# A change to a kernel

A Trainium2 kernel in raw Bass. Each change is traced through the code before it is run; then its result is given, and at the end why.

## The inputs

From the reference program:

~~~python
D_MODEL = 1024
BATCH = 1
SEQ = 256
DEPTH = 4
DEC_BATCH = 1
DEC_SEQ = 64
PAST_LEN = 128
CHUNK = 64
N_MIXERS = 3
N_A = (DEPTH + 2) // 3
N_B = (DEPTH + 1) // 3
N_C = DEPTH // 3
NORM_EPS = 1e-6
ROPE_THETA = 500000.0
Q_BLOCK = 128
A_HEADS = 16
A_HEAD_DIM = 64
A_KV_HEADS = 2
A_ROT = A_HEAD_DIM // 4
IDX_HEADS = 8
IDX_DIM = 64
IDX_ROT = IDX_DIM // 4
TOPK_MAX = 256
A_O_Q = A_HEADS * A_HEAD_DIM
A_O_K = A_O_Q + A_KV_HEADS * A_HEAD_DIM
A_O_V = A_O_K + A_KV_HEADS * A_HEAD_DIM
A_O_QI = A_O_V + IDX_HEADS * IDX_DIM
A_O_KI = A_O_QI + IDX_DIM
A_IN = A_O_KI + IDX_HEADS
B_HEAD_DIM = 64
B_HEADS = D_MODEL // B_HEAD_DIM
B_DECAY_LORA = 64
B_ICL_LORA = 64
B_GATE_LORA = 128
B_GN_EPS = 64e-5
C_HEADS = 16
C_NOPE = 64
C_ROPE = 32
C_V = 64
C_Q_RANK = 512
C_KV_RANK = 256
C_IN = C_Q_RANK + C_KV_RANK + C_ROPE
D_FF = 2816
CONV_W = 3
kernel_name = 'hybrid_dsa_rwkv7_mla_convffn_step'
F32 = jnp.float32
~~~

The reference program's inputs, by name, type and shape:

~~~text
x_prompt: float32 [1, 256, 1024]
x_sample: float32 [1, 64, 1024]
cache_a_k: float32 [2, 1, 128, 2, 64]
cache_a_v: float32 [2, 1, 128, 2, 64]
cache_a_idx: float32 [2, 1, 128, 64]
state_b_wkv: float32 [1, 1, 16, 64, 64]
state_b_shift: float32 [1, 1, 1024]
cache_c_latent: float32 [1, 1, 128, 256]
cache_c_rope: float32 [1, 1, 128, 32]
state_ffn_conv: float32 [4, 1, 2, 5632]
n_mix: float32 [4, 1024]
n_ffn: float32 [4, 1024]
n_final: float32 [1024]
a_w_in: float32 [2, 1024, 1864]
a_w_out: float32 [2, 1024, 1024]
b_mu: float32 [1, 6, 1024]
b_w_rkv: float32 [1, 3, 1024, 1024]
b_w0: float32 [1, 1024]
b_w1: float32 [1, 1024, 64]
b_w2: float32 [1, 64, 1024]
b_a0: float32 [1, 1024]
b_a1: float32 [1, 1024, 64]
b_a2: float32 [1, 64, 1024]
b_g1: float32 [1, 1024, 128]
b_g2: float32 [1, 128, 1024]
b_k_k: float32 [1, 1024]
b_k_a: float32 [1, 1024]
b_r_k: float32 [1, 16, 64]
b_ln_w: float32 [1, 1024]
b_ln_b: float32 [1, 1024]
b_w_out: float32 [1, 1024, 1024]
c_w_in: float32 [1, 1024, 800]
c_g_q: float32 [1, 512]
c_g_kv: float32 [1, 256]
c_w_uq: float32 [1, 512, 1536]
c_w_ukv: float32 [1, 256, 2048]
c_w_out: float32 [1, 1024, 1024]
f_w_up: float32 [4, 1024, 5632]
f_w_conv: float32 [4, 3, 5632]
f_b_conv: float32 [4, 5632]
f_w_down: float32 [4, 2816, 1024]
~~~

## The kernel

This version passes the check below. Parts that the changes do not touch are left out, as marked.

~~~python
from contextlib import ExitStack
import numpy as np
import concourse.bass as bass
from concourse import mybir
F32 = mybir.dt.float32
F32R = mybir.dt.float32r
ALU = mybir.AluOpType
ACT = mybir.ActivationFunctionType
D, KD = 1024, 8
SEQ, DEC, PAST = 256, 64, 128
T = DEC + SEQ
KEYS = PAST + T
# ... lines 13 to 16 left out
PAIRS = 8
# ... lines 18 to 21 left out
A_SCALE, I_SCALE, C_SCALE = 64 ** -0.5, 512 ** -0.5, 96 ** -0.5
DECAY = -float(np.exp(np.float32(-0.5)))
VECS = [("f_w_conv", 4 * 3 * 44), ("f_b_conv", 4 * 44), ("state_ffn_conv", 4 * 2 * 44), ("n_mix", 32), ("n_ffn", 32),
# ... lines 25 to 111 left out
SWAP_A = list(range(8, 16)) + list(range(8)) + list(range(16, 32))
SWAP_C = list(range(16, 32)) + list(range(16))
def vectors(inputs):
    rows = np.concatenate([inputs[name].reshape(-1, 128) for name, _ in VECS])
# ... lines 116 to 119 left out
        self.layer = None
UNITS = ((0, 128), (128, 384), (384, 512), (512, 768), (768, 960))
def build(nc, i_, o_):
    slabs, first_slab = [], {}
    def begin(key):
        first_slab[key] = len(slabs)
# ... lines 126 to 132 left out
    for layer in range(DEPTH):
        mixer, inst = layer % 3, layer // 3
# ... lines 135 to 181 left out
    with ExitStack() as ctx:
# ... lines 183 to 194 left out
        def sem(name):
            return ctx.enter_context(nc.semaphore(name))
        xT = sb("xT", [128, KD, T])
# ... lines 198 to 204 left out
        XH = sb("XH", [128, KD, T], F32R)
        XL = sb("XL", [128, KD, T], F32R)
# ... lines 207 to 227 left out
        def C(name, rows=128):
# ... lines 229 to 243 left out
        OH = take("OH", [128, KD, T], F32R)
        OL = take("OL", [128, KD, T], F32R)
# ... lines 246 to 248 left out
        sums = take("sums", [128, 3, 8])
# ... lines 250 to 258 left out
        KIT = take("KIT", [128, KEYS])
        QIT = take("QIT", [128, 4, T])
# ... lines 261 to 269 left out
        relu = take("relu", [128, 2, 576])
# ... lines 271 to 280 left out
        QD = take("QD", [128, PAIRS, T])
        cosr = take("cosr", [128, T])
        sinr = take("sinr", [128, T])
# ... lines 284 to 342 left out
        psum = [ctx.enter_context(nc.psum_tensor(f"bank{b}", [128, 512], F32)) for b in range(8)]
        w_raw = [sem("w_raw0"), sem("w_raw1")]
        (w_hi, w_lo, mm_done, con_in, con_rest, vec_in, x_in, cache_in, stored) = map(
            sem, "w_hi w_lo mm_done con_in con_rest vec_in x_in cache_in stored".split())
        (xt_ready, x_done, sq_done, ssq_done, ms_done, rms_done, xn_done) = map(
            sem, "xt_ready x_done sq_done ssq_done ms_done rms_done xn_done".split())
        (u_evac, c2_done, hist_done, ust_done, ffn_step, silu_done, g_done, ust_turned, ust_copied) = map(
            sem, "u_evac c2_done hist_done ust_done ffn_step silu_done g_done ust_turned ust_copied".split())
        (tile_evac, perm_done, cos_done, rope_done, turned, turned_in, rows_out, dots_done, relu_done, score_done,
         mask_done, mask_copied, picked) = map(sem, ("tile_evac perm_done cos_done rope_done turned turned_in rows_out dots_done "
                                             "relu_done score_done mask_done mask_copied picked").split())
        (qk_done, max_done, exp_done, prob_done, pt_turned, pt_act, pt_dve, pv_done, oh_done, ol_done) = map(
            sem, "qk_done max_done exp_done prob_done pt_turned pt_act pt_dve pv_done oh_done ol_done".split())
        rows_turned = sem("rows_turned")
        (swap_done, dve_c, act_c, pool_c, pads_set, y_turned, y_copied, xh_done, rstd_done, u_raw, cosr_done, rows_scaled) = map(
            sem, "swap_done dve_c act_c pool_c pads_set y_turned y_copied xh_done rstd_done u_raw cosr_done rows_scaled".split())
        NORMS = [("in", 8)]
        for layer in range(DEPTH):
            if layer % 3 == 2:
                NORMS += [("ckv", 2), ("cq", 4)]
            NORMS += [("mid", 8), ("end", 8)]
        norm_base = np.cumsum([0] + [n for _, n in NORMS]).tolist()
        norm_of, k_ = {}, 1
        for layer in range(DEPTH):
            norm_of[layer, "mix"] = k_ - 1
# ... lines 368 to 386 left out
        for layer in range(DEPTH):
# ... lines 388 to 391 left out
        (mix_done, rkv_evac, lora_in, lora_mid, lora_act, lora_out, lora_evac, shift_set, shift_turned, shift_out) = map(
            sem, "mix_done rkv_evac lora_in lora_mid lora_act lora_out lora_evac shift_set shift_turned shift_out".split())
        (mx_done, lora_mix, mix_raw, mix_hi, cc_done, decay_done, kk_sq, hs_done, hs_root, hs_inv, fanned, kk_used, gain_done, keys_done, bonus_in, bonus_out) = map(
            sem, "mx_done lora_mix mix_raw mix_hi cc_done decay_done kk_sq hs_done hs_root hs_inv fanned kk_used gain_done keys_done bonus_in bonus_out".split())
        (state_in, rec_begun, rec_pe, rec_act, rec_dve, kb_done, p0_done, iqt_done, y_sq, y_var, y_root, y_normed, y_parts) = map(
            sem, "state_in rec_begun rec_pe rec_act rec_dve kb_done p0_done iqt_done y_sq y_var y_root y_normed y_parts".split())
        state_stored, gate_done = sem("state_stored"), sem("gate_done")
        row_ms, row_rms, row_scale, y_scaled, y_sample_scaled, y_tail_scaled, y_stored = map(
            sem, "row_ms row_rms row_scale y_scaled y_sample_scaled y_tail_scaled y_stored".split())
        (placed, cqn_done, lat_parts, mla_turned, mla_cached, kc_rope, latf_done) = map(
            sem, "placed cqn_done lat_parts mla_turned mla_cached kc_rope latf_done".split())
# ... lines 403 to 435 left out
            if name in ON_DVE:
                eng.wait_ge(rec_dve, DVE_AT[name, c])
            else:
                eng.wait_ge(rec_act, ACT_AT[name, c])
        def over_pairs(name):
# ... lines 441 to 449 stand in the diff
        def _(sp):
            early = FIRST_CONSTS
            sp.dma_start(con[:, 0:early], i_["const"][:, 0:early]).then_inc(con_in, 16)
            xs, xp = i_["x_sample"][0], i_["x_prompt"][0]
            sp.dma_start(xin[0:64, 0, :], xs).then_inc(x_in, 16)
# ... lines 455 to 461 left out
            def wait_free(n):
                if not isinstance(n, int) or n >= 2:
                    sp.wait_ge(w_hi, n - 1)
                    sp.wait_ge(w_lo, n - 1)
            def low_rank_weights():
                sp.wait_ge(x_done, 8 * xs_of[norm_of[1, "mix"]] + 8)
# ... lines 468 to 504 left out
        R0, E0, Q0, ROWS_BEFORE = {}, {}, {}, {}
        r_, e_, q_, w_ = 0, 0, 0, 0
        for layer in range(DEPTH):
# ... lines 508 to 519 left out
        def _(pool):
# ... lines 521 to 538 left out
            def split_lo(n, first, end):
                pool.wait_ge(w_hi, n + 1)
                pool.wait_ge(w_lo, n)
                w_ = slabs[n].kt * slabs[n].w // 4
                for part in range(first, end):
                    c_ = slice(w_ * part, w_ * part + w_)
                    ins = pool.tensor_tensor(lo[n % 2][:, c_], raw[n % 2][:, c_], hi[n % 2][:, c_].bitcast(F32), ALU.subtract)
                if end == 4:
                    ins.then_inc(w_lo, 1)
# ... lines 548 to 550 left out
            def rope_cos(q, t_count, cos, rows=128):
                pool.wait_ge(tile_evac, t_count)
                if q >= 2:
                    pool.wait_ge(rope_done, q - 1)
                pool.tensor_tensor(qcos[0:rows, q % 2, :], qraw[0:rows, q % 2, :], cos, ALU.mult).then_inc(cos_done, 1)
            def rope_sum(q, sin, dst, rows=128):
                c_, s_ = qcos[0:rows, q % 2, :], qsin[0:rows, q % 2, :]
                pool.wait_ge(swap_done, q + 1)
                chain(pool.tensor_tensor(s_, s_, sin, ALU.mult))
                pool.wait_ge(cos_done, q + 1)
                pool.tensor_tensor(dst, c_, s_, ALU.add).then_inc(rope_done, 1)
# ... lines 562 to 593 left out
            def pool_rwkv(layer):
# ... lines 595 to 624 left out
                pool.wait_ge(mm_done, done_after[s0 + 11])
# ... lines 626 to 643 left out
            def pool_mla(layer):
                E, Rb, Q = E0[layer], R0[layer], Q0[layer]
                pool.wait_ge(x_done, 8 * xs_of[norm_of[layer, "mix"]] + 8)
# ... lines 647 to 651 left out
                pool.wait_ge(tile_evac, E + 3)
                pool.tensor_tensor(qcos[0:96, Rb % 2, :], qraw[0:96, Rb % 2, :], C("cos_c", 96), ALU.mult).then_inc(cos_done, 1)
                squares(norm_of[layer, "cq"], 4)
                pool.wait_ge(ssq_done, norm_base[norm_of[layer, "cq"] + 1])
                pool.wait_ge(rope_done, Rb + 1)
# ... lines 657 to 659 left out
                for z, (c, n_) in enumerate(TILES):
                    pool.wait_ge(rows_out, ROWS_BEFORE[layer] + z + 1)
# ... lines 662 to 664 left out
                for h in range(16):
                    if h >= 4:
                        pool.wait_ge(qk_done, Q + h // 2 - 1)
                    rope(Rb + 1 + h, E + 31 + h + 1, C("cos_c", 96), C("sin_c", 96), QT[0:96, (h // 2) % 2, h % 2, :], 96)
            for layer in range(DEPTH):
                mixer, inst = layer % 3, layer // 3
                if mixer == 0:
                    if inst:
                        pool.wait_ge(x_done, 8 * xs_of[norm_of[layer, "mix"]] + 8)
                    for dup in range(2):
                        for g in range(2):
                            pool.dma_start(ck[:, g, dup, :], i_["cache_a_k"][inst, 0, :, g, :]).then_inc(cache_in, 16)
                        pool.dma_start(ci[:, dup, :], i_["cache_a_idx"][inst, 0]).then_inc(cache_in, 16)
                    pool.dma_start(Vc[:, :], i_["cache_a_v"][inst, 0].rearrange("p g d -> p (g d)")).then_inc(cache_in, 16)
                    pool.wait_ge(rstd_done, norm_of[layer, "mix"] + 1)
                    pool.wait_ge(con_rest, 16)
                    pool.tensor_tensor(cosr[:, :], C("cos_a"), rstd[:, :], ALU.mult)
                    pool.tensor_tensor(sinr[:, :], C("sin_a"), rstd[:, :], ALU.mult).then_inc(cosr_done, 1)
                    pool.wait_ge(cosr_done, inst + 1)
                    new = slice(PAST, KEYS)
                    dsts = [KT[:, 0, new], KT[:, 1, new], KIT[:, new], QIT[:, 0, :], QIT[:, 1, :], QIT[:, 2, :], QIT[:, 3, :]]
                    for r_, t_ in enumerate(A_ROPE[:9 - 2]):
                        rope(R0[layer] + r_, E0[layer] + t_ + 1, cosr[:, :], sinr[:, :], dsts[r_])
                    for z, (c, n_) in enumerate(TILES):
                        pool.wait_ge(rows_out, ROWS_BEFORE[layer] + z + 1)
                        if z == 0:
                            dst = [o_[q][inst, 0] for q in ("a_k_sample", "a_v_sample", "a_idx_sample")]
                        else:
                            dst = [o_[q][inst, 0, 128 * (z - 1):128 * z] for q in ("a_k_prompt", "a_v_prompt", "a_idx_prompt")]
# ... lines 694 to 709 stand in the diff
                    squares(norm_of[layer, "ffn"])
                else:
                    pool_mla(layer)
                    squares(norm_of[layer, "ffn"])
                ffn(layer)
                pool.wait_ge(ust_copied, layer + 1)
# ... lines 716 to 721 left out
        def _(pe):
            ident, ones = C("ident"), C("ones")
            def ready(n):
                pe.wait_ge(w_lo, n + 1)
            def parts(n):
                s = slabs[n]
                return (t[n % 2][:, 0:s.kt * s.w].rearrange("p (k w) -> p k w", w=s.w) for t in (hi, lo))
            def product(out, n, c0, xh, xl, m=128, start=True, stop=True, before=None, first=0, end=None):
                wh, wl = parts(n)
                kt = slabs[n].kt
                for k in range(first, end or kt):
                    if before:
                        before(k)
                    a, b = wh[:, k, c0:c0 + m], wl[:, k, c0:c0 + m]
                    pe.matmul(out, a, xh(k), start=(start and k == 0), stop=False)
                    pe.matmul(out, a, xl(k), start=False, stop=False)
                    last = pe.matmul(out, b, xh(k), start=False, stop=(stop and k == kt - 1))
                if end is None:
                    last.then_inc(mm_done, 1)
# ... lines 741 to 750 left out
            for k in range(KD):
                if k >= 4:
                    pe.wait_ge(x_done, k - 3)
# ... lines 754 to 756 left out
            def qk(q, qt, kt_of, kdim):
                if q:
                    pe.wait_ge(max_done, q)
# ... lines 760 to 779 left out
            def values(q, vals):
                pe.wait_ge(pt_act, q + 1)
                pe.wait_ge(pt_dve, q + 1)
                if q:
                    pe.wait_ge(ol_done, q)
# ... lines 785 to 791 left out
                for e in range(2):
                    vc = vals(e)[0]
                    pe.matmul(outs[e][:, 0:64], vc, PT[:, 384 + 64 * e:448 + 64 * e], start=True, stop=False, skip_group_check=True)
                for e in range(2):
                    vs = vals(e)[1]
# ... lines 797 to 809 stand in the diff
                for m in range(KD):
# ... lines 811 to 820 stand in the diff
                wait()
                for m in range(KD):
                    n = s0 + m // 2
                    if m % 2 == 0:
                        ready(n)
                    if m >= 2:
                        pe.wait_ge(x_done, xb + m - 1)
                    product(psum[4 + m % 2][:, 0:T], n, 128 * (m % 2), xh, xl)
            def ffn(layer):
                F0 = NF * layer
                u0, d0 = first_slab[layer, "up"], first_slab[layer, "down"]
                jn = norm_of[layer, "ffn"]
                def up(f, n, j, first, before=None):
                    pe.wait_ge(w_lo, f + (u0 + 1))
                    if not first:
                        pe.wait_ge(u_raw, f + (F0 - 1))
                    for h in range(2):
                        product(psum[2 * j + h][:, 0:T], n, 128 * h, lambda k: XH[:, k, :], lambda k: XL[:, k, :],
                                before=before if h == 0 else None)
# ... lines 840 to 846 left out
                xb = 8 * xs_of[norm_next(layer)]
# ... lines 848 to 860 left out
                def down(m, j):
                    for half in range(2):
                        if half == 0:
                            pe.wait_ge(x_done, m + (xb - 1))
# ... lines 865 to 899 left out
            def dsa(layer):
                inst, s0, jn = layer // 3, first_slab[layer, "mix"], norm_of[layer, "mix"]
                E, Rb, Q = E0[layer], R0[layer], Q0[layer]
                slab_of = [0, 0, 0, 1, 1, 2, 2, 3, 3] + [4 + j // 2 for j in range(8)]
                col_of = [0, 128, 136, 0, 128, 0, 128, 0, 128] + [128 * (j % 2) for j in range(8)]
                def project(t):
                    n = s0 + slab_of[t]
                    ready(n)
                    if t >= 2:
                        pe.wait_ge(tile_evac, E + t - 1)
                    product(psum[q_bank(t)][:, 0:T], n, col_of[t], lambda k: XH[:, k, :],
                            lambda k: XL[:, k, :], before=x_ready(jn) if t == 0 else None)
                    if t == 0:
                        mean_square(jn)
                for t in range(9):
                    project(t)
# ... lines 916 to 918 left out
                turn(psum[3][:, 256:384], ci[:, :, :].rearrange("p u d -> p (u d)")).then_inc(turned, 1)
                pe.wait_ge(rope_done, Rb + 3)
                pe.wait_ge(rows_scaled, inst + 1)
                for z, (c, n_) in enumerate(TILES):
                    b = psum[(6, 7, 4)[z]]
                    for g in range(2):
                        turn(b[0:n_, 64 * g:64 * g + 64], KT[0:64, g, PAST + c:PAST + c + n_])
                    turn(b[0:n_, 128:256], VTf[:, c:c + n_])
                    turn(b[0:n_, 256:320], KIT[0:64, PAST + c:PAST + c + n_])
                    turn(b[0:n_, 320:448], WIf[:, c:c + n_]).then_inc(rows_turned, 1)
# ... lines 929 to 966 stand in the diff
                pe.wait_ge(lora_in, 96)
                for z in range(2):
                    for a in range(3):
                        r_ = (slice(0, 64), slice(64, 128), slice(0, 128))[a]
                        c_ = (slice(0, 64), slice(64, 128), slice(128, 256))[a]
                        for k in range(4 * z, 4 * z + 4):
# ... lines 973 to 1008 left out
                for i in range(24):
# ... lines 1010 to 1014 left out
                    product(psum[i % 2][:, 0:T], n, 128 * (i % 2), lambda k: xh[:, k, :], lambda k: xl[:, k, :],
                            before=(lambda k: pe.wait_ge(mix_done, KD * j + k + 1)) if i % 8 == 0 else None)
# ... lines 1017 to 1196 left out
            def pe_mla(layer):
                s0, jn = first_slab[layer, "mix"], norm_of[layer, "mix"]
                E, Rb, Q = E0[layer], R0[layer], Q0[layer]
                def rows_turn():
                    pe.wait_ge(latf_done, 2)
                    pe.wait_ge(rope_done, Rb + 1)
# ... lines 1203 to 1209 left out
                for t in range(7):
                    n = s0 + (0 if t < 3 else 1 + (t - 3) // 2)
                    ready(n)
                    if t >= 2:
                        pe.wait_ge(tile_evac, E + t - 1)
# ... lines 1215 to 1218 left out
                    if t == 3:
                        pe.wait_ge(tile_evac, E + 3)
                        kpe = qraw[:, Rb % 2, :]
                        pe.matmul(psum[3][0:96, 0:T], C("place"), kpe, start=True, stop=True)
                        pe.matmul(psum[1][0:96, 0:T], C("place_rot"), kpe, start=True, stop=True).then_inc(perm_done, 1)
# ... lines 1224 to 1230 left out
                for j in range(2):
                    n = s0 + 3 + j
                    ready(n)
                    wh, wl = parts(n)
                    for st, c in enumerate((0, 128, 192, 320)):
                        e_ = 7 + 12 * j + st
                        pe.wait_ge(tile_evac, E + e_ - 1)
# ... lines 1238 to 1243 left out
                        last.then_inc(mm_done, 1)
                        if j == 0 and st == 2:
                            rows_turn()
                            pe.wait_ge(rows_out, ROWS_BEFORE[layer] + 1)
                            mean_square(norm_of[layer, "cq"])
                    for h in range(8):
                        e_ = 11 + 12 * j + h
                        pe.wait_ge(tile_evac, E + e_ - 1)
                        product(psum[0 if e_ % 2 == 0 else 2][:, 0:KEYS], n, 128 * h, lambda k: LATH[:, k, :], lambda k: LATL[:, k, :])
                def project(h):
                    n = s0 + 5 + h // 4
                    ready(n)
                    pe.wait_ge(tile_evac, E + 31 + max(h - 1, 0))
                    if h == 0:
                        pe.wait_ge(cqn_done, 4)
                    product(psum[h % 2][0:96, 0:T], n, 96 * (h % 4), lambda k: XH[:, k, :], lambda k: XL[:, k, :], m=96)
                for h in range(4):
                    project(h)
                def pair_qk(p):
                    pe.wait_ge(rope_done, Rb + 1 + 2 * p + 2)
                    if p == 0:
                        pe.wait_ge(kc_rope, 1)
                        pe.wait_ge(mla_cached, 1)
                        pe.wait_ge(rows_out, ROWS_BEFORE[layer] + 3)
                        pe.wait_ge(placed, 1)
                    qk(Q + p, lambda e: QT[0:96, p % 2, e, :], lambda e: KC[0:96, 2 * p + e, :], 96)
                pair_qk(0)
                project(4)
                project(5)
                pair_qk(1)
                project(6)
                project(7)
                for p in range(PAIRS):
# ... lines 1277 to 1288 stand in the diff
                (dsa, pe_rwkv, pe_mla)[layer % 3](layer)
                ffn(layer)
        @block.scalar
        def _(act):
            chain = Chain(act, act_c)
            def split_hi(n, n_expr=None, raw_count=None):
                s_ = slabs[n]
                act.wait_ge(w_raw[n % 2], raw_after[n] if raw_count is None else raw_count)
                if n_expr is None:
                    if n >= 2:
                        act.wait_ge(mm_done, done_after[n - 2])
                else:
                    act.wait_ge(mm_done, n_expr)
                w_ = s_.kt * s_.w
                act.activation(hi[n % 2][:, 0:w_], raw[n % 2][:, 0:w_], ACT.Copy).then_inc(w_hi, 1)
# ... lines 1304 to 1318 left out
            for k in range(KD):
                act.wait_ge(xt_ready, k + 1)
                act.copy(xT[:, k, :], psum[2 + k % 4][:, 0:T]).then_inc(x_done, 1)
                square(0, k, xT[:, k, :], lambda: act.wait_ge(x_done, k + 1))
                if k == 2:
                    split_hi(0)
            def exps(q):
                act.wait_ge(max_done, q + 1)
# ... lines 1327 to 1336 left out
            def out_hi(q, p):
                act.wait_ge(pv_done, q + 1)
                act.copy(OH[:, p, :], psum[2][:, 0:T]).then_inc(oh_done, 1)
            def mixer_out(layer, split=0):
                s0, j = first_slab[layer, "out"], norm_of[layer, "ffn"]
                xb = 8 * xs_of[j]
                for m in range(KD):
                    if m % 2 == 0 and m // 2 >= split:
                        split_hi(s0 + m // 2 + 1)
                    square(j, m, xT[:, m, :], lambda: act.wait_ge(x_done, xb + m + 1))
            def ffn(layer):
# ... lines 1348 to 1357 left out
                def step(f, j, n_later, raw_count, mm_free, first, tile0):
                    act.wait_ge(mm_done, f * 2 + (done_after[u0] - 2 + 2))
# ... lines 1360 to 1390 left out
                xb = 8 * xs_of[jn]
# ... lines 1392 to 1397 left out
                def down(m, k, raw2, mm2, sq_wait):
# ... lines 1399 to 1403 left out
                    act.wait_ge(x_done, m + (xb + 1))
                    act.wait_ge(ssq_done, c - 1)
                    act.activation(sq[:, (norm_base[jn] + k) % 2, :], xT[:, bass.ds(m, 1), :].rearrange("p o n -> p (o n)"), ACT.Square).then_inc(sq_done, 1)
# ... lines 1407 to 1438 left out
            def dsa(layer):
                inst, s0 = layer // 3, first_slab[layer, "mix"]
                E, Rb, Q = E0[layer], R0[layer], Q0[layer]
                firsts = {0: 0, 3: 1, 5: 2, 7: 3, 11: 5, 13: 6}
                done = done_after[s0 - 1] if s0 else 0
                def evac(t):
                    if t in firsts:
                        split_hi(s0 + firsts[t] + 1)
                    if t == 0:
                        root(norm_of[layer, "mix"])
                    act.wait_ge(mm_done, done + t + 1)
                    if t == 2:
                        dst = WIf[:, :]
                    elif t == 4:
                        dst = VTf[:, :]
                    else:
                        r = Rb + A_ROPE.index(t)
                        if r >= 2:
                            act.wait_ge(swap_done, r - 1)
                            act.wait_ge(cos_done, r - 1)
                        dst = qraw[:, r % 2, :]
                    act.activation(dst, psum[q_bank(t)][:, 0:T], ACT.Copy, scale=-1.0 if t >= 9 else 1.0).then_inc(tile_evac, 1)
                for t in range(9):
                    evac(t)
                for z, (c, n_) in enumerate(TILES):
                    act.wait_ge(rows_turned, ROWS_BEFORE[layer] + z + 1)
                    b = psum[(6, 7, 4)[z]]
                    act.copy(Ko[0:n_, z, :], b[0:n_, 0:128])
                    act.copy(Vt[0:n_, z, :], b[0:n_, 128:256])
                    act.copy(KIo[0:n_, z, :], b[0:n_, 256:320])
# ... lines 1469 to 1480 stand in the diff
                act.activation(MK[0:64, 384:576], SW[0:64, 384:576], ACT.Relu, bias=C("eps", 64)[:, 3:4], scale=MASK_SLOPE).then_inc(mask_done, 1)
                act.wait_ge(mask_done, 2 * inst + 1)
# ... lines 1483 to 1500 stand in the diff
                done = done_after[s0 - 1]
                split_hi(s0 + 1)
                def high(j, k):
                    act.wait_ge(mix_raw, KD * j + k + 1)
                    act.copy((XH, XH2, XH)[j][:, k, :], xn[:, k % 2, :]).then_inc(mix_hi, 1)
                def highs(j, first, end):
                    for k in range(first, end):
                        high(j, k)
                def middle(a):
                    r_ = (slice(0, 64), slice(64, 128), slice(0, 128))[a]
# ... lines 1511 to 1521 left out
                def tile(i):
                    act.wait_ge(mm_done, done + i + 1)
# ... lines 1524 to 1608 left out
                def evac(name, c, dst):
                    act.wait_ge(rec_pe, PE_AT[name, c])
                    act.copy(dst[:, :, :], bank(name, c)).then_inc(rec_act, 1)
# ... lines 1612 to 1666 left out
            def act_mla(layer):
                s0 = first_slab[layer, "mix"]
                E, Rb, Q = E0[layer], R0[layer], Q0[layer]
                done = done_after[s0 - 1]
                nq, nkv = norm_of[layer, "cq"], norm_of[layer, "ckv"]
                def evac(e_, dst, rows, cols_, b):
                    act.wait_ge(mm_done, done + e_ + 1)
                    act.copy(dst, psum[b][0:rows, 0:cols_]).then_inc(tile_evac, 1)
# ... lines 1675 to 1705 left out
                def head(h):
                    r = Rb + 1 + h
                    act.wait_ge(swap_done, r - 1)
                    act.wait_ge(cos_done, r - 1)
# ... lines 1710 to 1736 left out
        def _(dve):
            chain = Chain(dve, dve_c)
            def split_lo(n, count=None):
                s_ = slabs[n]
                dve.wait_ge(w_hi, n + 1 if count is None else count)
                w_ = s_.kt * s_.w
                dve.tensor_tensor(lo[n % 2][:, 0:w_], raw[n % 2][:, 0:w_], hi[n % 2][:, 0:w_].bitcast(F32),
                                  ALU.subtract).then_inc(w_lo, 1)
# ... lines 1745 to 1748 left out
            def x_parts(j, k, c=None):
# ... lines 1750 to 1753 left out
                dve.wait_ge(x_done, c + (8 * xs_of[j] + 1))
# ... lines 1755 to 1763 left out
            def swap(q, t_count, mask, rows=128):
                dve.wait_ge(tile_evac, t_count)
                if q >= 2:
                    dve.wait_ge(rope_done, q - 1)
                dve.stream_shuffle(qsin[0:rows, q % 2, :], qraw[0:rows, q % 2, :], mask).then_inc(swap_done, 1)
            def maxima(q, masks, scale):
                dve.wait_ge(qk_done, q + 1)
                if q % PAIRS >= 3:
                    dve.wait_ge(pt_turned, q - 2)
                elif q:
                    dve.wait_ge(pt_turned, q // PAIRS * PAIRS)
                src = [psum[3][:, 0:128], psum[3][:, 128:384], psum[4][:, 0:128], psum[4][:, 128:384], psum[5][:, 0:192]]
                for u, (a, b) in enumerate(UNITS):
                    ins = dve.tensor_tensor_reduce(LS(q)[:, a:b], src[u], masks[u], -scale, 3.0e38, ALU.add, ALU.min,
                                                   negmax[:, slot(q), u:u + 1])
                ins.then_inc(max_done, 1)
# ... lines 1780 to 1787 left out
                if q:
                    dve.wait_ge(pv_done, q)
                dve.tensor_copy(PT[:, 0:512], psum[6][:, 0:512]).then_inc(pt_dve, 1)
            def out_lo(q, p):
                dve.wait_ge(oh_done, q + 1)
                dve.tensor_tensor(OL[:, p, :], psum[2][:, 0:T], OH[:, p, :].bitcast(F32), ALU.subtract).then_inc(ol_done, 1)
# ... lines 1794 to 1803 stand in the diff
                u0, d0 = first_slab[layer, "up"], first_slab[layer, "down"]
                def gate(f, j):
                    dve.wait_ge(silu_done, f + F0)
                    dve.tensor_tensor(gated[:, :], silu[:, :], conv[:, 1 - j, 1, :], ALU.mult).then_inc(ffn_step, 1)
                    dve.wait_ge(ffn_step, (f + (F0 - 1)) * 6 + 5)
                    gh = GH[:, bass.ds(f + -1, 1), :].rearrange("p o n -> p (o n)")
# ... lines 1810 to 1813 left out
                split_lo(u0 + 1)
                scale_of(norm_of[layer, "ffn"])
                def step(f, j, n_later, hi_count, first):
                    split_lo(n_later, hi_count)
                    if not first:
# ... lines 1819 to 1821 left out
                    for tap in (1, 0):
                        w_ = VOFF["f_w_conv"] + (layer * 3 + tap) * 44
                        for h in range(2):
                            if tap == 0:
                                dve.wait_ge(ffn_step, (f + F0) * 6 + 1 + h)
                            dve.scalar_tensor_tensor(out=conv[:, j, h, :], in0=upad[:, j, h, tap:tap + TG],
                                                     scalar=V[:, bass.ds(f + (w_ + NF * h), 1)], in1=conv[:, j, h, :],
                                                     op0=ALU.mult, op1=ALU.add).then_inc(ffn_step, 1)
# ... lines 1830 to 1839 left out
                def down(m, k, hi_count, mm_count):
# ... lines 1841 to 1844 left out
                    dve.wait_ge(mm_done, mm_count)
# ... lines 1846 to 1848 left out
                    dve.tensor_tensor(x[:, 64:T], x[:, 64:T], ps[:, 66:TG], ALU.add).then_inc(x_done, 1)
                    if jn in LATE:
                        x_parts(jn, None, m)
                    if jn == norm_final:
                        if not (isinstance(m, int) and m < 2):
                            dve.wait_ge(y_turned, m + -1)
                        dve.wait_ge(x_done, m + (8 * xs_of[jn] + 1))
# ... lines 1856 to 1866 left out
            def dsa(layer):
                inst, s0 = layer // 3, first_slab[layer, "mix"]
                E, Rb, Q = E0[layer], R0[layer], Q0[layer]
                lo_at = {0: 1, 2: 2, 3: 3, 5: 4}
                for r in range(7):
# ... lines 1872 to 1875 left out
                    if r == 4:
                        dve.wait_ge(tile_evac, E + 5)
# ... lines 1878 to 1880 left out
                dve.wait_ge(turned, inst + 1)
                dve.tensor_copy(KT[:, :, 0:PAST], psum[3][:, 0:256].rearrange("p (g n) -> p g n", g=2))
                dve.tensor_copy(KIT[:, 0:PAST], psum[3][:, 256:384]).then_inc(turned_in, 1)
                split_lo(s0 + 5)
                parts = ((0, 128, 0, 128), (1, 128, 128, 384), (2, 64, 384, 576))
                wi_of = (1, 2, 0)
                for h in range(8):
                    dve.wait_ge(relu_done, 8 * inst + h + 1)
                    if h:
                        dve.wait_ge(score_done, 8 * inst + h)
# ... lines 1891 to 1897 left out
                    ins.then_inc(score_done, 1)
                dve.wait_ge(score_done, 8 * inst + 8)
# ... lines 1900 to 1902 left out
                for r in range(8):
                    live = parts if r < 6 else parts[:2]
# ... lines 1905 to 1909 left out
                    if r == 5:
                        ins.then_inc(picked, 1)
                        dve.wait_ge(picked, 2 * inst + 1)
                    elif r == 7:
                        ins.then_inc(picked, 1)
                    else:
                        chain(ins)
                    if r in (0, 1, 3, 5):
                        swap(Rb + 7 + (r + 1) // 2, E + 10 + (r + 1) // 2, SWAP_A)
                dve.wait_ge(mask_done, 2 * inst + 2)
                dve.wait_ge(mask_copied, 16 * (inst + 1))
# ... lines 1921 to 1938 stand in the diff
                s0 = first_slab[layer, "mix"]
                j = norm_of[layer, "mix"]
                scale_of(j)
                def normed(z):
                    k_ = slice(4 * z, 4 * z + 4)
                    for k in range(4 * z, 4 * z + 4):
                        ins = dve.scalar_tensor_tensor(out=HN[:, k, :], in0=xT[:, k, :], scalar=gain(GAIN[j], k), in1=rstd[:, :],
# ... lines 1946 to 1950 left out
                def mixed(dst, k, mu):
                    return dve.scalar_tensor_tensor(out=dst, in0=XX[:, k, :], scalar=vcol("b_mu", 8 * mu + k),
                                                    in1=HN[:, k, :], op0=ALU.mult, op1=ALU.add)
# ... lines 1954 to 1962 left out
                def mix(j, first, end):
# ... lines 1964 to 1988 left out
                dve.wait_ge(mm_done, done_after[s0 + 3])
# ... lines 1990 to 1996 left out
                for k in range(KD):
                    dve.tensor_tensor_scan(HN[:, k, :], C("scan_keep"), LW[:, k, :], 0.0, ALU.mult, ALU.add).then_inc(cc_done, 1)
# ... lines 1999 to 2017 left out
                def bonus(m):
# ... lines 2019 to 2021 left out
                    dve.scalar_tensor_tensor(out=XX[:, m, :], in0=XX[:, m, :], scalar=vcol("b_ln_b", m), in1=G[:, m, :],
                                             op0=ALU.add, op1=ALU.mult).then_inc(bonus_out, 1)
# ... lines 2024 to 2050 left out
                def ready(name, c):
                    dve.wait_ge(rec_pe, PE_AT[name, c])
                    return bank(name, c)
# ... lines 2054 to 2064 left out
                def state_step(c):
                    b_, new = ready("z", c), Z[(c + 1) % 2]
                    end = over_rows(Dend[:, :, c])
# ... lines 2068 to 2141 left out
            def dve_mla(layer):
                s0 = first_slab[layer, "mix"]
                E, Rb, Q = E0[layer], R0[layer], Q0[layer]
# ... lines 2145 to 2193 left out
                masks = [C("off0"), C("off1"), C("off0"), C("off1"), C("zero")]
# ... lines 2195 to 2241 left out
    arrays, ins, outs = {}, {}, {}
# ... lines 2243 to 2245 left out
        ins[name] = nc.dram_tensor(f"in_{name}", a.shape, F32, kind="ExternalInput").ap()
    for name, table in (("const", constants()), ("vec", vectors(inputs))):
        arrays[f"in_{name}"] = table
        ins[name] = nc.dram_tensor(f"in_{name}", table.shape, F32, kind="ExternalInput").ap()
# ... lines 2250 to 2254 left out
~~~

## The check

Each version is built for the chip and then run in the instruction-level simulator with its race detector on. The run must end, and the outputs must be finite and agree with the reference within bounds. A version can fail by a data race, a semaphore race, a deadlock, NaN or inf, wrong values, a read of memory that it has not written, or a refusal by the build. The simulator fills memory that was never written with NaN and refuses most reads of bytes that still belong to an earlier tile.

## Change 1, to the kernel above

~~~diff
--- before.py
+++ after.py
@@ -441,9 +441,11 @@
             return C(name).rearrange("p (o n) -> p o n", o=1).to_broadcast([128, PAIRS, CHUNK])
         def over_rows(t):
             return t.rearrange("p (q o) -> p q o", o=1).to_broadcast([128, PAIRS, CHUNK])
+        def out_bank(m):
+            return (4, 5, 3)[m % 3]
         def q_bank(t):
             return t % 2 if t >= 9 else 2 * (t % 2)
-        DOT_BANKS = ((0, 1), (2, 7), (3, 5), (4, 6))
+        DOT_BANKS = ((2, 3, 4), (5, 6, 7))
         STORES_AT = {}
         block = ctx.enter_context(nc.Block())
         @block.sync
@@ -694,16 +696,33 @@
                         store(dst[0].rearrange("p g d -> p (g d)"), Ko[0:n_, z, :])
                         store(dst[1].rearrange("p g d -> p (g d)"), Vt[0:n_, z, :])
                         store(dst[2], KIo[0:n_, z, :])
+                    def query_cos(p):
+                        rope_cos(R0[layer] + 7 + p, E0[layer] + 9 + p + 1, cosr[:, :])
+                    def query_sum(p):
+                        rope_sum(R0[layer] + 7 + p, sinr[:, :], QD[:, p, :])
+                    out = first_slab[layer, "out"]
+                    query_cos(0)
+                    query_cos(1)
+                    split_lo(first_slab[layer, "mix"] + 6, 0, 4)
+                    query_sum(0)
+                    query_sum(1)
+                    query_cos(2)
+                    query_sum(2)
+                    split_lo(first_slab[layer, "mix"] + 7, 0, 4)
+                    query_cos(3)
+                    query_cos(4)
                     for p in range(PAIRS):
-                        rope_cos(R0[layer] + 7 + p, E0[layer] + 9 + p + 1, cosr[:, :])
-                        if p == 2:
-                            split_lo(first_slab[layer, "mix"] + 7, 0, 4)
-                        rope_sum(R0[layer] + 7 + p, sinr[:, :], QD[:, p, :])
-                        if p == 0:
-                            split_lo(first_slab[layer, "mix"] + 6, 0, 4)
-                    for p in range(2, 6):
                         pool.wait_ge(prob_done, Q0[layer] + p + 1)
-                        split_lo(first_slab[layer, "out"] + p // 2 - 1, 2 * (p % 2), 2 * (p % 2) + 2)
+                        if p + 3 < PAIRS:
+                            query_sum(p + 3)
+                        if p + 5 < PAIRS:
+                            query_cos(p + 5)
+                        if p in (3, 4):
+                            split_lo(out, p - 3, p - 2)
+                        if p == 5:
+                            split_lo(out, 2, 4)
+                        if p >= 6:
+                            split_lo(out + 1, 2 * p - 12, 2 * p - 10)
                     squares(norm_of[layer, "ffn"])
                 elif mixer == 1:
                     pool_rwkv(layer)
@@ -797,13 +816,12 @@
                     last = pe.matmul(outs[e][:, 0:64], vs, PT[0:64, 896 + 64 * e:960 + 64 * e], start=False, stop=True,
                                      skip_group_check=True)
                 last.then_inc(pv_done, 1)
-            def out_begun(layer, p):
-                s0, last = first_slab[layer, "out"], Q0[layer] + PAIRS
-                m, end = (0, 5) if p == 5 else (1, 6)
-                pe.wait_ge(max_done, last)
-                pe.wait_ge(ol_done, Q0[layer] + end)
-                ready(s0)
-                product(psum[4 + m][:, 0:T], s0, 128 * m, lambda k: OH[:, k, :], lambda k: OL[:, k, :], end=end)
+            def out_begun(layer, m):
+                n, end = first_slab[layer, "out"] + m // 2, 5 + m
+                pe.wait_ge(max_done, Q0[layer] + PAIRS)
+                ready(n)
+                product(psum[out_bank(m)][:, 0:T], n, 128 * (m % 2), lambda k: OH[:, k, :], lambda k: OL[:, k, :], end=end,
+                        before=lambda k: pe.wait_ge(ol_done, Q0[layer] + k + 1))
             def attention_out(layer):
                 s0, q = first_slab[layer, "out"], Q0[layer]
                 xb = 8 * xs_of[norm_of[layer, "ffn"]]
@@ -811,10 +829,10 @@
                     n = s0 + m // 2
                     if m % 2 == 0:
                         ready(n)
-                    if m >= 2:
-                        pe.wait_ge(x_done, xb + m - 1)
-                    product(psum[4 + m % 2][:, 0:T], n, 128 * (m % 2), lambda k: OH[:, k, :], lambda k: OL[:, k, :],
-                            before=(lambda k: pe.wait_ge(ol_done, q + k + 1)) if m == 0 else None, first=(5, 6, 0)[min(m, 2)])
+                    if m >= 3:
+                        pe.wait_ge(x_done, xb + m - 2)
+                    product(psum[out_bank(m)][:, 0:T], n, 128 * (m % 2), lambda k: OH[:, k, :], lambda k: OL[:, k, :],
+                            before=(lambda k: pe.wait_ge(ol_done, q + k + 1)) if m == 0 else None, first=(5, 6, 7, 0)[min(m, 3)])
             def mixer_out(layer, xh, xl, wait):
                 s0 = first_slab[layer, "out"]
                 xb = 8 * xs_of[norm_of[layer, "ffn"]]
@@ -929,38 +947,63 @@
                 pe.wait_ge(rope_done, Rb + 7)
                 pe.wait_ge(turned_in, inst + 1)
                 pe.wait_ge(rows_out, ROWS_BEFORE[layer] + 3)
-                for h2 in range(4):
+                def dots(h2):
                     if h2 >= 2:
                         pe.wait_ge(relu_done, 8 * inst + 2 * h2 - 2)
                     rows = [slice(64 * e, 64 * e + 64) for e in range(2)]
-                    banks = [DOT_BANKS[(2 * h2 + e) % 4] for e in range(2)]
+                    banks = DOT_BANKS[h2 % 2]
                     for e in range(2):
-                        pe.matmul(psum[banks[e][0]][:, 0:128], QIT[rows[e], h2, 64:192], KIT[rows[e], 192:320], start=True, stop=True)
+                        pe.matmul(psum[banks[e]][:, 0:128], QIT[rows[e], h2, 64:192], KIT[rows[e], 192:320], start=True, stop=True)
                     for e in range(2):
-                        pe.matmul(psum[banks[e][0]][:, 128:384], QIT[rows[e], h2, 192:320], KIT[rows[e], 192:448], start=True, stop=True)
+                        pe.matmul(psum[banks[e]][:, 128:384], QIT[rows[e], h2, 192:320], KIT[rows[e], 192:448], start=True, stop=True)
                     for e in range(2):
-                        pe.matmul(psum[banks[e][1]][0:64, 0:192], QIT[rows[e], h2, 0:64], KIT[rows[e], 0:192], start=True, stop=True
+                        pe.matmul(psum[banks[2]][0:64, 192 * e:192 * e + 192], QIT[rows[e], h2, 0:64], KIT[rows[e], 0:192], start=True, stop=True
                                   ).then_inc(dots_done, 1)
-                pe.wait_ge(relu_done, 8 * inst + 6)
-                for t in range(9, 15):
-                    project(t)
+                dots(0)
+                dots(1)
+                project(9)
+                dots(2)
+                dots(3)
                 def pair_qk(p):
                     pe.wait_ge(rope_done, Rb + 8 + p)
                     if p == 0:
                         pe.wait_ge(relu_done, 8 * inst + 8)
                     qk(Q + p, lambda e: QD[64 * e:64 * e + 64, p, :], lambda e: KT[64 * e:64 * e + 64, p // 4, :], 64)
+                def tile_15():
+                    n = s0 + slab_of[15]
+                    wh, wl = parts(n)
+                    out, c = psum[q_bank(15)][:, 0:T], slice(col_of[15], col_of[15] + 128)
+                    pe.wait_ge(w_hi, n + 1)
+                    pe.wait_ge(tile_evac, E + 14)
+                    for k in range(KD):
+                        pe.matmul(out, wh[:, k, c], XH[:, k, :], start=(k == 0), stop=False)
+                        pe.matmul(out, wh[:, k, c], XL[:, k, :], start=False, stop=False)
+                    ready(n)
+                    for k in range(KD):
+                        last = pe.matmul(out, wl[:, k, c], XH[:, k, :], start=False, stop=(k == KD - 1))
+                    last.then_inc(mm_done, 1)
+                def tile_16(first, end):
+                    if first == 0:
+                        pe.wait_ge(tile_evac, E + 15)
+                    product(psum[q_bank(16)][:, 0:T], s0 + slab_of[16], col_of[16], lambda k: XH[:, k, :], lambda k: XL[:, k, :],
+                            first=first, end=end)
+                for t in range(10, 15):
+                    project(t)
                 pair_qk(0)
-                project(15)
+                tile_15()
                 pair_qk(1)
-                project(16)
+                tile_16(0, 4)
+                pair_qk(2)
                 for p in range(PAIRS):
-                    if p + 2 < PAIRS:
-                        pair_qk(p + 2)
                     turn_probs(Q + p)
+                    if p + 3 < PAIRS:
+                        pair_qk(p + 3)
+                    else:
+                        out_begun(layer, p - 5)
+                    if p < 2:
+                        tile_16(4 + 2 * p, 6 if p == 0 else None)
                     g = slice(64 * (p // 4), 64 * (p // 4) + 64)
                     values(Q + p, lambda e: (Vc[:, g], Vt[0:64, 0, g], Vt[:, 1, g], Vt[:, 2, g]))
-                    if p in (5, 6):
-                        out_begun(layer, p)
                 attention_out(layer)
             def pe_rwkv(layer):
                 s0 = first_slab[layer, "mix"]
@@ -1277,12 +1320,13 @@
                     if p + 2 < PAIRS:
                         pair_qk(p + 2)
                     turn_probs(Q + p)
+                    if p + 4 < PAIRS:
+                        project(2 * p + 8)
                     def vals(e):
                         c = slice(64 * (2 * p + e), 64 * (2 * p + e) + 64)
                         return VC[:, 0, c], VC[0:64, 1, c], VC[:, 2, c], VC[:, 3, c]
                     values(Q + p, vals)
                     if p + 4 < PAIRS:
-                        project(2 * p + 8)
                         project(2 * p + 9)
                 mixer_out(layer, lambda k: OH[:, k, :], lambda k: OL[:, k, :], lambda: pe.wait_ge(ol_done, Q + PAIRS))
             for layer in range(DEPTH):
@@ -1469,12 +1513,12 @@
                     act.copy(WI[0:n_, z, :], b[0:n_, 440:448]).then_inc(rows_out, 1)
                 split_hi(s0 + 5)
                 for h in range(8):
-                    act.wait_ge(dots_done, 8 * inst + h + 1)
+                    act.wait_ge(dots_done, 8 * inst + h // 2 * 2 + 2)
                     if h >= 2:
                         act.wait_ge(score_done, 8 * inst + h - 1)
-                    main, samp = DOT_BANKS[h % 4]
-                    act.activation(relu[:, h % 2, 0:384], psum[main][:, 0:384], ACT.Relu)
-                    act.activation(relu[0:64, h % 2, 384:576], psum[samp][0:64, 0:192], ACT.Relu).then_inc(relu_done, 1)
+                    e, banks = h % 2, DOT_BANKS[h // 2 % 2]
+                    act.activation(relu[:, e, 0:384], psum[banks[e]][:, 0:384], ACT.Relu)
+                    act.activation(relu[0:64, e, 384:576], psum[banks[2]][0:64, 192 * e:192 * e + 192], ACT.Relu).then_inc(relu_done, 1)
                 for t in range(9, 14):
                     evac(t)
                 act.wait_ge(picked, 2 * inst + 1)
@@ -1483,18 +1527,19 @@
                 act.dma_start(MK[64:128, 384:576], MK[0:64, 384:576]).then_inc(mask_copied, 16)
                 act.wait_ge(picked, 2 * inst + 2)
                 act.activation(MK[:, 0:384], SW[:, 0:384], ACT.Relu, bias=C("eps")[:, 3:4], scale=MASK_SLOPE).then_inc(mask_done, 1)
+                evac(14)
                 exps(Q)
-                evac(14)
                 evac(15)
                 exps(Q + 1)
-                evac(16)
                 for p in range(PAIRS):
                     pt_copy(Q + p)
                     if p + 2 < PAIRS:
                         exps(Q + p + 2)
                     out_hi(Q + p, p)
-                    if p in (1, 3):
-                        split_hi(s0 + 8 + p // 2)
+                    if p == 1:
+                        evac(16)
+                    if p in (2, 4):
+                        split_hi(s0 + 7 + p // 2)
                 mixer_out(layer, 1)
             def act_rwkv(layer):
                 s0 = first_slab[layer, "mix"]
@@ -1794,10 +1839,13 @@
             def mixer_out(layer, split=0):
                 s0 = first_slab[layer, "out"]
                 for m in range(KD):
-                    if m % 2 == 0 and m // 2 >= split:
+                    if m % 2 == 0 and m // 2 >= 2 * split:
                         split_lo(s0 + m // 2 + 1)
                     dve.wait_ge(mm_done, done_after[s0 - 1] + m + 1)
-                    dve.tensor_tensor(xT[:, m, :], xT[:, m, :], psum[4 + m % 2][:, 0:T], ALU.add).then_inc(x_done, 1)
+                    bank_ = out_bank(m) if split else 4 + m % 2
+                    dve.tensor_tensor(xT[:, m, :], xT[:, m, :], psum[bank_][:, 0:T], ALU.add).then_inc(x_done, 1)
+                    if split and m == 1:
+                        split_lo(s0 + 2)
                     x_parts(norm_of[layer, "ffn"], m)
             def ffn(layer):
                 F0 = NF * layer
@@ -1921,18 +1969,18 @@
                 masks = [MK[:, 0:128], MK[:, 128:384], MK[:, 0:128], MK[:, 128:384], MK[:, 384:576]]
                 maxima(Q, masks, -A_SCALE)
                 swap(Rb + 11, E + 14, SWAP_A)
+                maxima(Q + 1, masks, -A_SCALE)
                 probs(Q)
-                maxima(Q + 1, masks, -A_SCALE)
-                swap(Rb + 12, E + 15, SWAP_A)
+                maxima(Q + 2, masks, -A_SCALE)
                 for p in range(PAIRS):
-                    if p + 2 < PAIRS:
-                        maxima(Q + p + 2, masks, -A_SCALE)
                     pt_copy(Q + p)
                     if p + 1 < PAIRS:
                         probs(Q + p + 1)
-                    if p < 2:
-                        swap(Rb + 13 + p, E + 16 + p, SWAP_A)
+                    if p + 3 < PAIRS:
+                        maxima(Q + p + 3, masks, -A_SCALE)
                     out_lo(Q + p, p)
+                    if p < 3:
+                        swap(Rb + 12 + p, E + 15 + p, SWAP_A)
                 dve.wait_ge(w_lo, s0 + 10)
                 mixer_out(layer, 1)
             def dve_rwkv(layer):
~~~

### Trace

1. Hunks in order.
 - `out_bank` cycles banks 4, 5, 3. `DOT_BANKS` becomes (2,3,4) and (5,6,7).
 - Pool: query ropes split into cos and sum. Splits of slabs s0+6, s0+7, out and out+1 move, touching qcos, qsin, QD, `w_lo`, `rope_done`.
 - PE: `out_begun` takes m = 0..2, and `attention_out` uses three banks.
 - PE: `dots`, `tile_15`, `tile_16`, with QK three pairs ahead.
 - PE MLA: one `project` moves ahead of `values`.
 - ACT: relu banks, evac(14..16), `split_hi` places.
 - DVE: `mixer_out` banks and splits; order of maxima, probs and swaps.

2. Dots banks. Trip h2=0 writes main scores to banks 2 and 3, and both sample parts to bank 4, columns 0:192 and 192:384 (384 of 512 words). ACT reads after `dots_done, 8 * inst + h // 2 * 2 + 2`, so head 0 waits for both sample matmuls and cannot read bank 4 during the second. h2=2 reuses 2,3,4 after `relu_done` 8·inst+2 (heads 0 and 1 read); h2=3 reuses 5,6,7 after 4. The first use of 4, 6, 7 follows `rows_out` +3, and bank 3 follows `turned_in`. Bank 2's tile 7 was evacuated by ACT ahead of the `rows_out` increments.

3. Do the two sample matmuls collide with each other? They read rows 0:64 and 64:128, so they are different row tiles, and both write partitions 0:64 of bank 4, back to back. The Trainium skill's PSUM page says different row tiles may not write one bank and quadrant at once, and software must prevent it. The old code gave each e its own bank. Both sit on one PE queue, where matmuls complete in program order, and each has start=True on disjoint columns with no later accumulation, so values in issue order are right. Whether the checker models overlap inside the PE queue is not shown. This stays open as a risk.

4. `project(9)` between dots: q_bank(9)=1, outside the dots banks. It waits `tile_evac` E+8 and slab s0+4, whose lo the DVE makes before the score loop. project(10) in bank 0 waits E+9, which is tile 8's evacuation. No cycle: relu for heads 0 and 1 needs only dots(0).

5. Pool against ACT, first trips. cos(0) waits E+10 and cos(1) E+11, in slots Rb+7 and Rb+8 modulo 2; cos(1) needs `rope_done` Rb+7, already reached. `split_lo(s0+6)` needs ACT's split in evac(11), which needs tile 10's matmul only. evac(12) needs `cos_done` Rb+9, given by cos(1). sum(0) and sum(1) need swaps Rb+7 and Rb+8 (DVE r=0,1). cos(2) needs E+12, and evac(13) needs its Rb+10. Slab s0+7 is split by ACT before evac(13). cos(3) needs E+13 and cos(4) E+14 with `rope_done` Rb+10 from sum(2). These all chain forward.

6. PE at the start. tile_15 reads hi after `w_hi` s0+8 and lo after `ready(n)`. Its bank 1 is free by E+14 (tile 13). ACT's evac(14) needs `cos_done` Rb+11 (cos(3)) and `swap_done` Rb+11 (DVE r=5). tile_16(0,4) waits E+15, and ACT reaches evac(14) without needing PE beyond project(14). evac(15) needs cos(4) and swap Rb+11, which DVE does after maxima(Q). maxima(Q) needs pair_qk(0), before tile_15. pair_qk(2) needs max_done Q+2 and sum(2). maxima(Q+2) precedes the loop.

7. tile_16 counting: parts 0:4, 4:6 and 6:8. The first two have an `end`, so no increment; the last passes None, and `range(first, end or kt)` runs k=6,7 with stop and one `mm_done`. `start` is true only at k=0. Bank 0 has no other printed user between.

8. Loop p=0: PE turns probs 0, then pair_qk(3) needs rope Rb+11. Pool's sum(3) waits prob_done Q+1, made by `probs(Q)` before DVE's loop. maxima(Q+3) waits pt_turned Q+1, just given. swap(Rb+12) needs E+15 and rope Rb+11.
 p=1: pair_qk(4) needs sum(4), whose swap Rb+11 is done. ACT's evac(16) needs swap Rb+12 (DVE p=0) and cos(5) (Pool p=0).
 p=2: cos(7) needs E+17 from ACT p=1. p=4: sum(7) needs swap Rb+14 from DVE p=2; pair_qk(7) follows.

9. Output start. PE p=5 uses m=0, end=5, ol_done up to Q+5, and values(4) has run. p=7 uses m=2, end=7, slab out+1. Pool finishes that slab at p=7 after prob_done Q+8, which DVE gives at p=6 without values(7). ACT's split of out is at p=2 and of out+1 at p=4; the latter waits for tile 16, finished at PE p=1. Quarters of out are (0,1), (1,2), (2,4); of out+1 (0,2), (2,4): each complete, incremented once. Banks 4, 5, 3 are free because max_done Q+8 is waited.

10. `attention_out` resumes at k=5, 6, 7 and 0 for later m. m=3 waits x_done xb+1, freeing bank 4; in general m-3 is read. DVE splits out+2 after m=1's x_done, out+3 at m=4, u0 at m=6. ACT's split of out+2 at m=2 needs only squares 0 and 1. `dve.wait_ge(w_lo, s0 + 10)` means both Pool splits are done. No slab is skipped.

11. Does bank 3 meet the FFN? m=5 leaves bank 3 to be read by DVE, and `up` writes banks 2j+h. The `before` callback runs for h=0, and x parts for k=7 follow DVE's read of m=5. Its body is left out, but the operands XH need it anyway, so bank 3 (j=1, h=1) comes later.

12. MLA: project(8) now precedes values(0) and waits E+38, so head 6 must be evacuated. Of the QK pairs, its swap and cosine needs (head 4) depend only on pair_qk(0). A cycle would arise if ACT puts head(6) or the weight split after out_hi(0). Those ACT lines are left out, so this cannot be settled here.

13. DVE slots: maxima q waits pt_turned q-2, so the slot of q-3 has been transposed. With maxima(Q+p+3) after pt_copy(p), the wait p+1 is already met. The slot(q) body is left out, but that wait fits three slots.

14. Weighing. No certain fault was found. The riskiest new access is the shared sample bank: ACT's read is closed by the pair-wide `dots_done` wait, and the two PE writes rest on queue order. Next is the MLA order, where a hang would need an unseen arrangement. The forecast is a pass, with moderate doubt.

Verdict before the run: it passes the check (chance of passing: 66 in 100).

### Result

The version failed with a data race.

~~~text
PsumBankConflict: PSUM bank conflict (core 0): PE WRITE(bank4) and the earlier PE WRITE(bank4) both use PSUM bank 4, partitions 0-31, and nothing orders them: the earlier instruction is PE instruction #264 and engine PE is only synchronized with PE instructions through #259. PSUM collision: two Tensor Engine matmuls from different row tiles (stationary operands at SBUF partitions 0 and 64, tiling mode 64x64) write the same PSUM bank quadrant (partitions 0-63 and 0-63) without ordering. The PE array runs different row tiles of one tiling mode concurrently; on trn2 this is NRT error 1004 (PSUM_COLLISION) at 4 or more fp32 columns per matmul and silently wrong sums at 1-2 columns.
Prior Instruction I-2280 :  PE Matmult out=[dt.float32@bank4_set:[[512, 64], [1, 192]]] in=[dt.float32@KIT_89_set:[[448, 64], [1, 192]], dt.float32@QIT_90_set:[[1280, 64], [1, 64]]] start_tensor_calc=True stop_tensor_calc=True tile_size=(64, 64) tile_position=(0, 0)  update:S[dots_done]++1
Current Instruction I-2281 :  PE Matmult out=[dt.float32@bank4_set+192:[[512, 64], [1, 192]]] in=[dt.float32@KIT_89_set+28672:[[448, 64], [1, 192]], dt.float32@QIT_90_set+81920:[[1280, 64], [1, 64]]] start_tensor_calc=True stop_tensor_calc=True tile_size=(64, 64) tile_position=(64, 0)  update:S[dots_done]++1
~~~

## Trying a fix

Step 3 already found this fault: PE #264 (I-2281, row tile 64, bank4 from column 192) follows I-2280 (row tile 0, column 0) in partitions 0-63, with PE synchronized only through #259. The queue order trusted there does not suffice. The `e=1` matmul must await its predecessor's `dots_done`, also for bank 7.

~~~diff
--- before.py
+++ after.py
@@ -958,4 +958,6 @@
                         pe.matmul(psum[banks[e]][:, 128:384], QIT[rows[e], h2, 192:320], KIT[rows[e], 192:448], start=True, stop=True)
                     for e in range(2):
+                        if e:
+                            pe.wait_ge(dots_done, 8 * inst + 2 * h2 + 1)
                         pe.matmul(psum[banks[2]][0:64, 192 * e:192 * e + 192], QIT[rows[e], h2, 0:64], KIT[rows[e], 0:192], start=True, stop=True
                                   ).then_inc(dots_done, 1)
~~~

The count 8·inst + 2·h2 + 1 is reached exactly when the first sample matmul of that pair completes, so the second cannot overlap it. The wait needs only the first sample matmul's increment, issued ahead of it on PE, and the second's own increment comes after the wait, hence no deadlock or semaphore race. Reuse of banks 4 and 7 by the next pair is covered by `relu_done`. A second fault may have been hidden, likeliest in the MLA order or the moved splits, whose partners are partly left out; a pass remains more likely. Chance of passing: 77 in 100.

The patched version passed the check.

The pass confirms that the wait on `dots_done` orders the two sample matmuls, in banks 4 and 7 alike; it was not run on a chip. This cures the fault and keeps the shared bank, giving up the overlap of each pair's second sample matmul with its first. The cause says "PE #264 (I-2281"; in the message #264 is the earlier instruction, so I-2280. No run tested the MLA order or the moved splits alone.

## Why change 1 failed

The deciding rule stands in the message and on the Trainium skill's PSUM page: different row tiles of one tiling mode may not write one bank and quadrant at once, and software must order them. Disjoint columns do not help. Before the change the two heads of each pair had separate sample banks, `((0, 1), (2, 7), (3, 5), (4, 6))`. The page records error 1004 for such writes of 4 or more columns; each here has 192. The failing version was not run on a chip.

The trace in hindsight. Step 3 found the exact pair and the right rule, then let it go: "Both sit on one PE queue, where matmuls complete in program order". The Trainium skill's tensor engine page says that tiles overlap, starting about 4 ns apart, so completion in order does not keep the writes apart. Printed code settled it: `rows = [slice(64 * e, 64 * e + 64) for e in range(2)]`, output `[0:64, ...]` for both, and no wait between the two trips.

The remark that the checker's treatment "is not shown" left open what the PSUM page cited in that step had already closed as a hardware rule. Step 14 then repeated it as "the two PE writes rest on queue order" and forecast a pass, with "No certain fault was found". Step 12's MLA doubt named no definite second fault; the patched version passed with its MLA hunk untouched.

To carry over. When a change moves matmuls from different row tiles of one tiling mode, here with operands that start at partitions 0 and 64, into one PSUM bank and quadrant, look for a wait on the first one's completion, or an explicit drain, before the second; disjoint columns and PE queue order do not order different row tiles of one tiling mode.
